# A change to a kernel

A Trainium2 kernel in Tile. Each change is traced through the code before it is run; then its result is given, and at the end why.

## The inputs

From the reference program:

~~~python
D_MODEL = 1024
BATCH = 1
SEQ = 256
DEPTH = 2
GRID_W = 64
CTX_LEN = 256
N_MIXERS = 4
N_CONV = len(range(0, DEPTH, N_MIXERS))
N_DIFF = len(range(1, DEPTH, N_MIXERS))
N_CHUNK = len(range(2, DEPTH, N_MIXERS))
N_SWA = len(range(3, DEPTH, N_MIXERS))
N_DENSE = len(range(0, DEPTH, 2))
N_MOE = len(range(1, DEPTH, 2))
HEAD_DIM = 64
ROPE_HALF = HEAD_DIM // 2
ROPE_BASE = 10000.0
Q_BLOCK = 128
DIFF_HEADS = D_MODEL // (2 * HEAD_DIM)
SWA_Q_HEADS = D_MODEL // HEAD_DIM
SWA_KV_HEADS = 4
SWA_GROUP = SWA_Q_HEADS // SWA_KV_HEADS
SWA_WINDOW = 128
CHUNK = 128
CM_WIDTH = 2 * D_MODEL
CM_GROUPS = 8
FFN_DIM = 2816
N_EXPERTS = 8
TOP_K = 2
MOE_BLOCK = 256
EPS = 1e-6
kernel_name = "hybrid_interleaved_diffusion_backbone"
~~~

The reference program's inputs, by name, type and shape:

~~~text
x: float32 [1, 256, 1024]
c: float32 [1, 1024]
ctx: float32 [1, 256, 1024]
c_ctx: float32 [1024]
ada_w: float32 [2, 1024, 6144]
ada_b: float32 [2, 6144]
norm_mix_g: float32 [2, 1024]
norm_ffn_g: float32 [2, 1024]
sc_in_w: float32 [1, 1024, 3072]
sc_conv_w: float32 [1, 3, 1024]
sc_out_w: float32 [1, 1024, 1024]
da_qkv_w: float32 [1, 1024, 3072]
da_out_w: float32 [1, 1024, 1024]
da_q_norm_g: float32 [1, 64]
da_k_norm_g: float32 [1, 64]
da_lambda: float32 [1, 4, 64]
da_sub_norm_g: float32 [1, 128]
cm_in_w: float32 [0, 1024, 4096]
cm_in_b: float32 [0, 4096]
cm_v_norm_g: float32 [0, 2048]
cm_ws: float32 [0, 8, 128, 128]
cm_bs: float32 [0, 8, 128]
cm_out_w: float32 [0, 2048, 1024]
sw_qkv_w: float32 [0, 1024, 1536]
sw_out_w: float32 [0, 1024, 1024]
sw_q_norm_g: float32 [0, 64]
sw_k_norm_g: float32 [0, 64]
sw_sink: float32 [0, 16]
ffn_w1: float32 [1, 1024, 2816]
ffn_w3: float32 [1, 1024, 2816]
ffn_w2: float32 [1, 2816, 1024]
moe_router_w: float32 [1, 1024, 8]
moe_router_b: float32 [1, 8]
moe_w1: float32 [1, 8, 1024, 2816]
moe_w3: float32 [1, 8, 1024, 2816]
moe_w2: float32 [1, 8, 2816, 1024]
~~~

## The kernel

This version passes the check below. Parts that the changes do not touch are left out, as marked.

~~~python
import math
from collections import deque
from contextlib import ExitStack
import numpy as np
import concourse.bass as bass
import concourse.tile as tile
from concourse import mybir
from concourse.masks import make_identity
from concourse._compat import with_exitstack
F32 = mybir.dt.float32
F32R = mybir.dt.float32r
BF16 = mybir.dt.bfloat16
AF = mybir.ActivationFunctionType
OP = mybir.AluOpType
AX = mybir.AxisListType
PSUM = bass.MemoryType.PSUM
P = 128
D = 1024
KT = D // P
T = 256
T2 = 2 * T
F = 2816
FT = F // P
EPS = 1e-6
U = 2048
B = U // P
GROUPS = (6, 8, 8)
ADA_PE = (0, 1, 3)
NE = 8
HV = (0, 63)
NCH = FT // 2
LAM = 0.8 - 0.6 * math.exp(-0.3)
class Loads:
    def __init__(self, nc, aps, slots):
        self.nc, self.aps, self.free, self.got, self.n = nc, aps, deque(slots), {}, 0
        self.short, self.until, self.limit = [], 0, len(aps)
    def advance(self, most=99):
        while self.free and self.n < self.limit and most:
            t = self.free.popleft()
            self.nc.sync.dma_start(t, self.aps[self.n])
            self.got[self.n] = t
            self.n += 1
            most -= 1
    def take(self, n):
        return self.got[n]
    def done(self, n):
        t = self.got.pop(n)
        if all(t is not x for x in self.short) or self.n < self.until:
            self.free.append(t)
        self.advance()
class Parts:
    def __init__(self, nc, loads, engines, slots):
        self.nc, self.loads, self.engines, self.free = nc, loads, engines, deque(slots)
        self.got, self.n, self.cur, self.spent, self.left, self.holding = {}, 0, 0, [], [], False
        self.limit, self.last_use = len(loads.aps), None
    def pump(self, most=99, between=None):
        while self.free and self.n in self.loads.got and self.n < self.limit and most:
            raw = self.loads.take(self.n)
            hi, lo = self.free.popleft()
            for c0, es in self.engines(self.n):
                if self.n in HV:
                    self.nc.vector.tensor_copy(hi[:, c0], raw[:, c0])
                else:
                    self.nc.scalar.copy(hi[:, c0], raw[:, c0])
                if between is not None:
                    between()
                for engine, c in es:
                    engine.tensor_tensor(out=lo[:, c], in0=raw[:, c], in1=hi[:, c].bitcast(F32), op=OP.subtract)
            self.loads.done(self.n)
            self.got[self.n] = hi, lo
            self.n += 1
            most -= 1
    def unit(self):
        if not self.holding:
            self.release()
        if self.cur not in self.got:
            self.pump()
        self.spent.append(self.cur)
        self.cur += 1
        return self.got[self.cur - 1]
    def __next__(self):
        if not self.left:
            hi, lo = self.unit()
            self.left = [(hi[:, b * P:(b + 1) * P], lo[:, b * P:(b + 1) * P]) for b in reversed(range(B))]
        return self.left.pop()
    def __iter__(self):
        return self
    def release(self, most=99):
        self.holding = False
        keep = [self.spent.pop()] if self.left else []
        for n in self.spent:
            self.free.append(self.got.pop(n))
        self.spent = keep
        self.pump(most)
    def give(self, n):
        for u in self.spent[:n]:
            t = self.got.pop(u)
            if t[0] is not self.last_use:
                self.free.append(t)
        self.spent = self.spent[n:]
        self.holding = bool(self.spent)
        self.pump(1)
@with_exitstack
def backbone(ctx: ExitStack, tc: tile.TileContext, i, out, stage=9):
    nc = tc.nc
    V, A, PE, PO = nc.vector, nc.scalar, nc.tensor, nc.gpsimd
    ctx.enter_context(tc.manual_schedule())
    const = ctx.enter_context(tc.tile_pool(name="const", bufs=1, reuse_waits="tile"))
    sm = ctx.enter_context(tc.tile_pool(name="sm", bufs=2, reuse_waits="tile"))
    held, temp = ExitStack(), ExitStack()
    p0 = held.enter_context(tc.tile_pool(name="p0", bufs=1, reuse_waits="tile"))
    tp = temp.enter_context(tc.tile_pool(name="tp", bufs=1, reuse_waits="tile"))
    def raw_slots(pool, n, name):
        return [pool.tile([P, U], F32, name=f"{name}{k}") for k in range(n)]
    def part_slots(pool, n, name):
        return [(pool.tile([P, U], F32R, name=f"{name}h{k}"), pool.tile([P, U], F32R, name=f"{name}l{k}")) for k in range(n)]
    units = [i["w0"][u] for u in range(49)] + [i["w1"][u] for u in range(16)]
    for e in range(NE):
        for c in range(NCH):
            units += [i["moe"][e, 3 * c], i["moe"][e, 3 * c + 1]]
            if e or c:
                e0, c0 = (e, c - 1) if c else (e - 1, NCH - 1)
                units.append(i["moe"][e0, 3 * c0 + 2])
    units.append(i["moe"][NE - 1, 3 * NCH - 1])
    ada_slots = raw_slots(const, 2, "ra")
    raws = raw_slots(const, 3, "rw")
    loads = Loads(nc, units, raws)
    ALL = slice(None)
    def engines(u):
        if u >= 69:
            return [(c, [(V, c)]) for c in (slice(0, 1024), slice(1024, U))]
        return [(ALL, [(V, ALL)])]
    slots = part_slots(const, 3, "w")
    parts = Parts(nc, loads, engines, slots)
    aloads = Loads(nc, [i["ada"][l, u] for l in range(2) for u in range(24)], ada_slots)
    def mm3(ps, wh, wl, xh, xl, first, last):
        PE.matmul(ps, wh, xh, start=first, stop=False)
        PE.matmul(ps, wh, xl, start=False, stop=False)
        PE.matmul(ps, wl, xh, start=False, stop=last)
    def mm(ps, w, hi, lo, c=slice(None), between=None):
        w = iter(w)
        for k in range(len(hi)):
            mm3(ps, *next(w), hi[k][:, c], lo[k][:, c], k == 0, k == len(hi) - 1)
            if k == 7 and between is not None:
                between()
    def half(s):
        return slice(s * T, (s + 1) * T)
    early = ExitStack()
    ctxp = early.enter_context(tc.tile_pool(name="ctxp", bufs=1, side="right", reuse_waits="tile"))
    cb = ctxp.tile([P, 2, D], F32, name="cb")
    cbf = cb.rearrange("p s d -> p (s d)")
    cT = p0.tile([P, KT, 2], F32, name="cT")
    xall = [pool.tile([P, KT, T], F32, name=f"x{n}") for n, pool in (("l", const), ("c", ctxp))]
    X = [[x[:, k] for k in range(KT)] for x in xall]
    adab = p0.tile([P, 2, 48], F32, name="adab")
    gain = p0.tile([P, 4, KT], F32, name="gain")
    convw = p0.tile([P, 3, KT], F32, name="convw")
    ones = const.tile([P, P], F32, name="ones")
    V.memset(ones, 1.0 / D)
    eps = const.tile([P, 1], F32, name="eps")
    V.memset(eps, EPS)
    one = const.tile([1, P], F32, name="one")
    V.memset(one, 1.0)
    ident = const.tile([P, P], F32, name="ident")
    make_identity(nc, ident)
    qkg = p0.tile([P, P], F32, name="qkg")
    rope = p0.tile([P, 2, 2, 2, 64], F32, name="rope")
    subg = const.tile([P, 1], F32, name="subg")
    nlam = const.tile([P, 1], F32, name="nlam")
    def attention_constants(p):
        nc.gpsimd.dma_start(qkg, i["qkg"].to_broadcast([P, P]))
        nc.gpsimd.dma_start(subg, i["subg"])
        tab = p.tile([P, 2, 2, 64], F32, name="tab")
        nc.gpsimd.dma_start(tab, i["rope"])
        lp = p.tile([P, 4, 64], F32, name="lp")
# ... lines 176 to 187 left out
        ld = p.tile([P, 2], F32, name="ld")
        for a in range(2):
            junk = p.tile([P, 64], F32, name="ljunk")
            V.scalar_tensor_tensor(junk, lp[:, 2 * a], 1.0, lp[:, 2 * a + 1], op0=OP.mult, op1=OP.mult, accum_out=ld[:, a:a + 1])
        A.activation(ld, ld, AF.Exp)
        V.tensor_tensor(out=nlam, in0=ld[:, 1:2], in1=ld[:, 0:1], op=OP.subtract)
        V.tensor_scalar(nlam, nlam, -LAM, None, op0=OP.add)
        yield
    def ada_end(l, u, m, src, ns=2):
        V.tensor_tensor(out=m[:, :, :ns], in0=src[:, :, :ns],
                        in1=adab[:, l, 2 * u:2 * u + 2, None].to_broadcast([P, 2, ns]), op=OP.add)
        if u % 12 < 8:
            g = gain[:, 2 * l + u // 12, u % 12:u % 12 + 1]
            V.tensor_scalar(m[:, 1, :ns], m[:, 1, :ns], 1.0, g, op0=OP.add, op1=OP.mult)
    def ada(l, u, ns=2):
        raw = aloads.take(24 * l + u)
        m = const.tile([P, 2, 2], F32, name=f"mod{l}_{u}")
        for a in range(2):
            for s in range(ns):
                junk = tp.tile([P, D], BF16, name="junk")
                V.scalar_tensor_tensor(junk, raw[:, a * D:(a + 1) * D], 1.0, cb[:, s], op0=OP.mult, op1=OP.mult,
                                       accum_out=m[:, a, s:s + 1])
        aloads.done(24 * l + u)
        ada_end(l, u, m, m, ns)
        return m
    def ada_pe(u):
        raw = aloads.take(u)
        ps = sps.tile([P, 2, 2], F32, name="st")
# ... lines 216 to 222 left out
        m = const.tile([P, 2, 2], F32, name=f"mod0_{u}")
        ada_end(0, u, m, ps)
        yield m
    class Squares:
        def __init__(self, pool=tp, bufs=5):
            self.acc, self.sq, self.pool, self.bufs = None, None, pool, bufs
        def put(self, x):
            new = self.pool.tile([P, T], F32, name="sq", bufs=self.bufs)
            A.activation(new, x, AF.Square)
            self.sum()
            self.sq = new
        def sum(self):
            if self.sq is not None:
                if self.acc is not None:
                    V.tensor_tensor(out=self.sq, in0=self.acc, in1=self.sq, op=OP.add)
                self.acc, self.sq = self.sq, None
            return self.acc
    def mean(acc, ps):
        PE.matmul(ps, ones, acc.sum(), start=True, stop=True)
        return ps
    def rstd(ps, s):
        rs = tp.tile([P, T], F32, name=f"rs{s}")
        A.activation(rs, ps, AF.Sqrt, bias=eps, scale=1.0)
        V.reciprocal(rs, rs)
        return rs
    def modulate(jobs):
        todo = deque()
        def low(s, t, m, hi, lo):
            V.scalar_tensor_tensor(lo[:, half(s)], t, m[:, 0, s:s + 1], hi[:, half(s)].bitcast(F32), op0=OP.add, op1=OP.subtract)
        for k, s, rs, m, hi, lo in jobs:
            t = tp.tile([P, T], F32, name="mt", bufs=5)
            V.scalar_tensor_tensor(t, X[s][k], m[:, 1, s:s + 1], rs, op0=OP.mult, op1=OP.mult)
            A.activation(hi[:, half(s)], t, AF.Identity, bias=m[:, 0, s:s + 1], scale=1.0)
            todo.append((s, t, m, hi, lo))
            if len(todo) > 2:
                low(*todo.popleft())
        for j in todo:
            low(*j)
    def gated(ps, k, g, s):
        V.scalar_tensor_tensor(X[s][k], ps, g[:, k % 2, s:s + 1], X[s][k], op0=OP.mult, op1=OP.add)
    nc.sync.dma_start(cT, i["cT"])
    start = ExitStack()
    pn = start.enter_context(tc.tile_pool(name="start", bufs=1, side="right", reuse_waits="tile"))
# ... lines 266 to 270 left out
    psc = pss.enter_context(tc.tile_pool(name="psc", bufs=1, space=PSUM, reuse_waits="tile"))
    sps = pss.enter_context(tc.tile_pool(name="pss", bufs=1, space=PSUM, reuse_waits="tile"))
    ps = [psc.tile([P, T2], F32, name=f"cb{n}") for n in range(4)]
    for n in range(4):
        PE.matmul(ps[n], one, crow[:, n * T2:(n + 1) * T2], start=True, stop=True)
    loads.limit = 1
# ... lines 277 to 281 left out
    loads.limit = 2
    loads.advance()
    aloads.advance(2)
    loads.limit = 3
# ... lines 286 to 291 left out
    def sums(s):
        c = sps.tile([P, 2], F32, name=f"st{s + 1}")
        acc = accs[s].sum()
        for t in range(2):
            PE.matmul(c[:, t:t + 1], acc[:, t * P:(t + 1) * P], ones[:, :1], start=True, stop=True)
        return c
    def root(c):
        r = sm.tile([P, 2], F32, name="col")
        A.activation(r, c, AF.Sqrt, bias=eps, scale=1.0)
        return r
    def spread_sums(s, r):
        V.reciprocal(r, r)
        pr = sps.tile([P, T], F32, name=f"st{s + 1}")
        for t in range(2):
            PE.matmul(pr[:, t * P:(t + 1) * P], r[:, t:t + 1].to_broadcast([P, P]), ident, start=True, stop=True)
        rs[s] = tp.tile([P, T], F32, name=f"rs{s}")
        A.copy(rs[s], pr)
# ... lines 309 to 321 left out
    def between():
        ms.append(next(run0))
        for s in range(2):
            spread_sums(s, r[s])
# ... lines 326 to 333 left out
    psp = l0.enter_context(tc.tile_pool(name="ps0", bufs=7, space=PSUM, reuse_waits="tile"))
    sps = l0.enter_context(tc.tile_pool(name="ps0s", bufs=1, space=PSUM, reuse_waits="tile"))
    def bank():
        return psp.tile([P, T2], F32, name="mm")
    def st():
        return sps.tile([P, T], F32, name="st")
    ah = [p0.tile([P, T2], F32R, name=f"ah{k}") for k in range(KT)]
    al = [p0.tile([P, T2], F32R, name=f"al{k}") for k in range(KT)]
    w = parts
    first = [bank() for _ in range(6)]
    def mod(k):
        modulate([(k, s, rs[s], ms[k], ah[k], al[k]) for s in range(2)])
    def main(k, between=None):
        for n, f in enumerate(first):
            mm3(f, *next(w), ah[k], al[k], k == 0, k == KT - 1)
            if n == 2 and between is not None:
                between()
# ... lines 351 to 354 left out
    parts.limit = 1
# ... lines 356 to 360 left out
    parts.limit = 2
# ... lines 362 to 370 left out
    parts.limit = 3
    parts.pump()
    loads.limit = len(units)
# ... lines 374 to 380 left out
    parts.limit = len(units)
# ... lines 382 to 386 left out
    with tc.tile_pool(name="sc", bufs=1, reuse_waits="tile") as pc:
        yp = [pc.tile([P, 2, T + 2], F32, name=f"yp{n}") for n in range(2)]
        for y in yp:
            V.memset(y, 0.0)
        uh = [pc.tile([P, T2], F32R, name=f"uh{k}") for k in range(KT)]
        ul = [pc.tile([P, T2], F32R, name=f"ul{k}") for k in range(KT)]
        def conv(j, cg, xv, bg):
            y = yp[j % 2]
            c = tp.tile([P, T2], F32, name="cs")
# ... lines 396 to 398 left out
            t = tp.tile([P, 2, T], F32, name="ct")
# ... lines 400 to 415 left out
        ps = [bank() for _ in range(4)]
# ... lines 417 to 424 left out
        def last_tiles(n, hi, lo, gates, acc, mods):
# ... lines 426 to 430 left out
            def norm(s):
                rs = rstd(mean(acc[s], st()), s)
                return [(k, s, rs, mods[k], ah[k], al[k]) for k in range(KT)]
            def add(f, m, s):
                gated(f[:, :T], m, gates[m // 2], s)
                acc[s].put(X[s][m])
# ... lines 437 to 460 left out
    with tc.tile_pool(name="ac", bufs=1, reuse_waits="tile") as pc, tc.tile_pool(name="ffn", bufs=9, reuse_waits="tile") as hp:
        consts = attention_constants(pc)
        def between():
            modulate(then())
            parts.pump(1)
        def h_tile():
            return hp.tile([P, T2], F32R, name="hh"), hp.tile([P, T2], F32R, name="hl")
        def ffn_act(p1, p3, h, c):
            g = tp.tile([P, T2], F32, name="cs")[:, c]
            A.activation(g, p1, AF.Silu)
            V.tensor_tensor(out=g, in0=p3, in1=g, op=OP.mult)
            A.copy(h[0][:, c], g)
            V.tensor_tensor(out=h[1][:, c], in0=g, in1=h[0][:, c].bitcast(F32), op=OP.subtract)
        h = [h_tile() for f in range(2)]
        ws = [[next(w) for k in range(2 * KT)] for f in range(2)]
# ... lines 476 to 513 left out
    if stage == 0:
# ... lines 515 to 517 left out
        held.close()
        early.close()
        for k in range(KT):
            nc.sync.dma_start(out[k][:, :T], X[0][k])
            nc.sync.dma_start(out[k][:, T:], X[1][k])
        return
    def bcast(col):
        return col.to_broadcast([P, P])
    def group(n, pr, ws, new):
        ps = [new() for _ in range(2)]
        for k in range(KT):
            if len(ws) == k // 4:
                ws.append(parts.unit())
            wh, wl = ws[k // 4]
            c = slice(k % 4 * T2, (k % 4 + 1) * T2)
            for p, t in zip(ps, (2 * pr, 2 * pr + 1)):
                tk = slice(t * P, (t + 1) * P)
                mm3(p, ah[k][:, tk], al[k][:, tk], wh[:, c], wl[:, c], k == 0, k == KT - 1)
            yield ps
    for k, q0 in enumerate(group(0, 0, [], bank)):
        if k == 1:
            parts.pump(1)
        elif k == 2:
            jobs = then()
        elif k == 5:
            parts.give(1)
            modulate(jobs)
    temp.close()
    early.close()
    on_right = ExitStack()
    moe = on_right.enter_context(tc.tile_pool(name="tm", bufs=1, side="right", reuse_waits="tile"))
    xt = moe.tile([P, 2, D], F32, name="xt")
    xf = moe.tile([P, KT, 2, P], F32, name="xf")
    wr = moe.tile([P, KT, NE], F32, name="wr")
    wrg = moe.tile([P, KT, NE], F32, name="wrg")
    br = moe.tile([1, NE], F32, name="br")
    shl = moe.tile([P, NE], F32, name="shl")
    nc.gpsimd.dma_start(wr, i["router"])
    nc.gpsimd.dma_start(br, i["router_b"])
    later = raw_slots(moe, 2, "rp")
    att = ExitStack()
    pa = att.enter_context(tc.tile_pool(name="at", bufs=1, side="right", reuse_waits="tile"))
    g1row = pa.tile([P, D], F32, name="g1row")
    qT = [later[0].rearrange("p (n j t) -> p n j t", n=2, j=4)[:, n] for n in range(2)]
    kT = [r.rearrange("p (j t) -> p j t", j=4) for r in ada_slots]
    flat = xall[0].rearrange("p k t -> p (k t)")
    vv = [[flat[:, t * T2:(t + 1) * T2] for t in range(4)], [later[1][:, t * T2:(t + 1) * T2] for t in range(4)]]
    proj = ExitStack()
    pq = proj.enter_context(tc.tile_pool(name="qkv", bufs=1, side="right", reuse_waits="tile"))
    def heads(a):
        return a.rearrange("p (h d) -> p h d", h=8)
    def qk_norm(ps, t, is_k):
        sq = pq.tile([P, T2], F32, name="qsq")
        A.activation(sq, ps, AF.Square)
        r = sm.tile([P, 8], F32, name="qr")
        V.tensor_reduce(r, heads(sq), axis=AX.X, op=OP.add)
        A.activation(r, r, AF.Sqrt, bias=eps, scale=1.0 / 64)
        V.reciprocal(r, r)
        x = pq.tile([P, T2], F32, name="qx", bufs=4)
        V.tensor_tensor(out=heads(x), in0=heads(ps), in1=r[:, :, None].to_broadcast([P, 8, 64]), op=OP.mult)
        if t >= 2:
            V.tensor_tensor(out=heads(x), in0=heads(x), in1=qkg[:, None, 64:].to_broadcast([P, 8, 64]), op=OP.mult)
            return x
        z = pq.tile([P, T2], F32, name="qz", bufs=2)
        xs = x.rearrange("p (h r b j) -> p h r b j", h=8, r=2, b=2)
        zs = z.rearrange("p (h r b j) -> p h r b j", h=8, r=2, b=2)
        rp = rope[:, is_k, 1, t].rearrange("p (r b j) -> p r b j", r=2, b=2)
        for r2 in range(2):
            for b in range(2):
                V.tensor_tensor(out=zs[:, :, r2, b], in0=xs[:, :, r2, 1 - b],
                                 in1=rp[:, None, r2, b].to_broadcast([P, 8, 16]), op=OP.mult)
        y = pq.tile([P, T2], F32, name="qy", bufs=2)
        V.tensor_tensor(out=heads(y), in0=heads(x), in1=rope[:, is_k, 0, t, None].to_broadcast([P, 8, 64]), op=OP.mult)
        return x, y, z
    def qk_end(a):
        if isinstance(a, tuple):
            x, y, z = a
            V.tensor_tensor(out=x, in0=y, in1=z, op=OP.add)
            return x
        return a
    def flip(x, t, dst):
        pt = bank()
        for j in range(4):
            PE.transpose(pt[:, j * P:(j + 1) * P], x[:, j * P:(j + 1) * P], ident)
        A.copy(dst[:, :, t * P:(t + 1) * P], pt.rearrange("p (n t) -> p n t", n=4))
    def gate_row(u, row, new):
        for n in range(2):
            pt = new()
            for k in range(4):
                f = 4 * n + k
                PE.matmul(pt[:, k * P:(k + 1) * P], bcast(mod1[u + f // 2][:, f % 2, 0:1]), ident, start=True, stop=True)
            A.copy(row[:, n * T2:(n + 1) * T2], pt)
    def rows():
        for k4 in range(0, KT, 4):
            for t in range(2):
                pt = bank()
                for k in range(4):
                    PE.transpose(pt[:, k * P:(k + 1) * P], X[0][k4 + k][:, t * P:(t + 1) * P], ident)
                A.copy(xt[:, t, k4 * P:(k4 + 4) * P], pt)
            yield
        gate_row(8, g1row, bank)
        yield
        pt = bank()[:, :NE]
        for k in range(KT):
            PE.matmul(pt, bcast(mod1[12 + k][:, 0, 0:1]), wr[:, k], start=k == 0, stop=False)
            PO.tensor_scalar(wrg[:, k], wr[:, k], mod1[12 + k][:, 1, 0:1], None, op0=OP.mult)
        PE.matmul(pt, one, br, start=False, stop=True)
        A.copy(shl, pt)
        yield
    order = [(1, 0), (2, 0), (2, 1), (3, 0), (3, 1), (4, 0), (4, 1)]
    prev, flips, extra = (0, 0, q0), deque(), rows()
    ws = []
    for n, pr in order:
        if pr == 0:
            parts.release()
            parts.holding = n > 1
            ws = []
        xs = []
        for k, ps in enumerate(group(n, pr, ws, bank)):
            pn_, ppr, pps = prev
            if pn_ < 4:
                if k in (1, 2):
                    xs.append(qk_norm(pps[k - 1], 2 * ppr + k - 1, pn_ > 1))
                elif k in (3, 4):
                    xs[k - 3] = qk_end(xs[k - 3])
                    flips.append((xs[k - 3], 2 * ppr + k - 3, qT[pn_] if pn_ < 2 else kT[pn_ - 2]))
            elif k in (1, 2):
                A.copy(vv[pn_ - 4][2 * ppr + k - 1], pps[k - 1])
            if k > 5 and (len(flips) > 2 or pr and n == 4):
                flip(*flips.popleft())
            if k == 5 and pr:
                parts.give(1)
            if k in (3, 5) and n > 1:
                next(extra, None)
        prev = n, pr, ps
    for t in range(2):
        A.copy(vv[0][2 + t], ps[t])
    proj.close()
    l0.close()
    pss = att.enter_context(tc.tile_pool(name="pss", bufs=2, space=PSUM, reuse_waits="tile"))
    psw = att.enter_context(tc.tile_pool(name="psw", bufs=1, space=PSUM, reuse_waits="tile"))
    pso = att.enter_context(tc.tile_pool(name="pso", bufs=1, space=PSUM, reuse_waits="tile"))
    psf = att.enter_context(tc.tile_pool(name="psf", bufs=2, space=PSUM, reuse_waits="tile"))
    aw = att.enter_context(tc.tile_pool(name="aw", bufs=1, side="right", reuse_waits="tile"))
    onh, onl = (aw.tile([P, 2, 8, P], F32R, name=f"on{n}") for n in range(2))
    oo = [xf[:, :, t] for t in range(2)]
    ss = aw.tile([P, 2, 8], F32, name="ss")
    z0 = aw.tile([P, 2, 8], F32, name="z0")
    heads16 = [(h, t) for t in range(2) for h in range(8)]
    S, E, WT = {}, {}, {}
    def scores(m):
        h, t = heads16[m]
        n, j = h // 4, h % 4
        ps = S[m] = pss.tile([P, 2, T2], F32, name="sc")
        for a in range(2):
            r = slice(64 * a, 64 * a + 64)
            PE.matmul(ps[:, a], qT[n][r, j, t * P:(t + 1) * P], kT[n][r, j], start=True, stop=True)
    def top(m):
        mx = sm.tile([P, 2], F32, name="mx")
        V.tensor_reduce(mx, S[m], axis=AX.X, op=OP.max)
        V.tensor_scalar(mx, mx, -0.125, None, op0=OP.mult)
        return mx
    def soft(m, mx):
        h, t = heads16[m]
        e = E[m] = aw.tile([P, 2, T2], F32, name="e", bufs=3)
        z1 = sm.tile([P, 1], F32, name="z1")
        for a in range(2):
            A.activation(e[:, a], S[m][:, a], AF.Exp, bias=mx[:, a:a + 1], scale=0.125,
                         accum_out=z1 if a else z0[:, t, h:h + 1])
        return z1
    def weigh(m, z1):
        h, t = heads16[m]
        r = sm.tile([P, 1], F32, name="zr")
        V.reciprocal(r, z1)
        V.scalar_tensor_tensor(r, z0[:, t, h:h + 1], nlam, r, op0=OP.mult, op1=OP.mult)
        V.scalar_tensor_tensor(E[m][:, 0], E[m][:, 1], r, E[m][:, 0], op0=OP.mult, op1=OP.add)
    def turn(m):
        pt = psw.tile([P, T2], F32, name="wt")
        for b in range(4):
            PE.transpose(pt[:, b * P:(b + 1) * P], E[m][:, 0, b * P:(b + 1) * P], ident)
        WT[m] = aw.tile([P, T2], F32, name="wT", bufs=3)
        A.copy(WT[m], pt)
    def value(m):
        h, t = heads16[m]
        ps = pso.tile([P, P], F32, name="o")
        for b in range(4):
            PE.matmul(ps, WT[m][:, b * P:(b + 1) * P], vv[h // 4][b][:, h % 4 * P:(h % 4 + 1) * P], start=b == 0, stop=b == 3)
        junk = aw.tile([P, P], F32, name="ojunk")
        A.activation(junk, ps, AF.Square, accum_out=ss[:, t, h:h + 1])
        A.copy(oo[t][:, h], ps)
    def subnorm(t, h0, h1):
        c = (slice(None), t, slice(h0, h1))
        q = sm.tile([P, 8], F32, name="sq8")[:, :h1 - h0]
        V.tensor_tensor(out=q, in0=z0[c], in1=z0[c], op=OP.mult)
        V.scalar_tensor_tensor(q, q, EPS * P, ss[c], op0=OP.mult, op1=OP.add)
        A.activation(q, q, AF.Sqrt, scale=1.0 / P)
        V.reciprocal(q, q)
        V.tensor_tensor(out=oo[t][:, h0:h1], in0=oo[t][:, h0:h1], in1=q[:, :, None].to_broadcast([P, h1 - h0, P]), op=OP.mult)
    def sub_t(t, h0, h1):
        pt = psw.tile([P, T2], F32, name="wt").rearrange("p (h q) -> p h q", h=4)[:, :h1 - h0]
        for h in range(h0, h1):
            PE.transpose(pt[:, h - h0], oo[t][:, h], ident)
        A.activation(onh[:, t, h0:h1], pt, AF.Identity, scale=subg)
        V.scalar_tensor_tensor(onl[:, t, h0:h1], pt, subg, onh[:, t, h0:h1].bitcast(F32), op0=OP.mult, op1=OP.subtract)
    wo = []
    def outp(ps, t, h, ns=range(2)):
        wh, wl = wo[h // 2]
        for n in ns:
            c = slice(h % 2 * D + n * T2, h % 2 * D + (n + 1) * T2)
            mm3(ps[n], onh[:, t, h], onl[:, t, h], wh[:, c], wl[:, c], h == 0, h == 7)
    def filler():
        parts.release(1)
        parts.holding = True
        ws = []
        for pr in range(2):
            for k, ps in enumerate(group(5, pr, ws, lambda: psf.tile([P, T2], F32, name="mm"))):
                if k == 2:
                    parts.pump(1)
                yield
            for t in range(2):
                A.copy(vv[1][2 * pr + t], ps[t])
    def routing(p):
        iota = p.tile([P, 2, P], F32, name="iota")
        PO.iota(iota.rearrange("p a s -> p (a s)"), pattern=[[1, 2 * P]], base=1, channel_multiplier=0,
                allow_small_or_imprecise_dtypes=True)
        tri = p.tile([P, P], BF16, name="tri")
        PO.memset(tri, 1.0)
        PO.affine_select(out=tri, in_=tri, pattern=[[1, P]], compare_op=OP.is_gt, fill=0.0, base=0, channel_multiplier=-1)
        onesb = p.tile([P, P], BF16, name="onesb")
        PO.memset(onesb, 1.0)
        low = p.tile([P, NE, NE], F32, name="low")
        PO.memset(low, 1.0)
        PO.affine_select(out=low, in_=low, pattern=[[1, NE], [-1, NE]], compare_op=OP.is_gt, fill=0.0, base=0, channel_multiplier=0)
        f = {n: p.tile([P, 2, NE], F32, name=n) for n in ("lg", "rank", "posp", "gate")}
        f["sel"] = p.tile([P, 2, NE], BF16, name="sel")
        f["gt"], f["eq"] = (p.tile([P, NE, NE], F32, name=n) for n in ("gt", "eq"))
        f["ms"], f["mx"] = (p.tile([P, 2], F32, name=n) for n in ("ms", "mx"))
        f["ms2"] = p.tile([P, 2, 2], F32, name="ms2")
        f["cnt"] = p.tile([P, 1 + NE], F32, name="cnt")
        f["cnti"] = p.tile([P, 1 + NE], mybir.dt.int32, name="cnti")
        return f | {"iota": iota, "tri": tri, "onesb": onesb, "low": low}
    fill, zs = filler(), {}
    out0 = None
    more = ExitStack()
    for m in range(19):
        if m < 16:
            scores(m)
        if 0 <= m - 3:
            value(m - 3)
        if 0 <= m - 2 < 16:
            turn(m - 2)
        if m < 16:
            mx = top(m)
        if 0 <= m - 1 < 16:
            weigh(m - 1, zs.pop(m - 1))
        if m < 16:
            zs[m] = soft(m, mx)
        if m < 6:
            for _ in range(3 if m < 5 else 2):
                next(fill, None)
        if m == 6:
            parts.release(1)
            held.close()
            pm = more.enter_context(tc.tile_pool(name="more", bufs=1, reuse_waits="tile"))
            parts.free.extend(part_slots(pm, 1, "x"))
            parts.last_use, xlo = parts.free[-1]
            parts.holding = True
            nh, nl = ([pm.tile([P, D], F32R, name=n), parts.last_use[:, c * D:(c + 1) * D]] for c, n in enumerate(("nh", "nl")))
            small = routing(pm)
            oh = [pm.tile([P, 2, P], F32R, name=f"oh{t}") for t in range(2)]
        if m in (7, 8, 9):
            parts.pump(1)
        if m == 11:
            subnorm(0, 0, 8)
        if m == 13:
            sub_t(0, 0, 4)
        if m == 14:
            sub_t(0, 4, 8)
        if m == 14:
            wo = [parts.unit() for _ in range(4)]
            out0 = [psf.tile([P, T2], F32, name="mm") for _ in range(2)]
        if m > 14:
            outp(out0, 0, m - 14 - 1)
        loads.free.extend({11: ada_slots[:1], 14: [flat], 15: ada_slots[1:] + later[:1], 18: later[1:]}.get(m, []))
        loads.advance()
        if m == 17:
            subnorm(1, 0, 6)
    subnorm(1, 6, 8)
    sub_t(1, 0, 4)
    for h in range(18 - 14, 8):
        outp(out0, 0, h)
    r = small
    def residual(t, n, ps):
        c = slice(n * T2, (n + 1) * T2)
        y = aw.tile([P, T2], F32, name="wT", bufs=3)
        V.tensor_tensor(out=y, in0=ps, in1=g1row[:, c], op=OP.mult)
        V.tensor_tensor(out=xt[:, t, c], in0=xt[:, t, c], in1=y, op=OP.add)
    def route_x(t, n):
        pt = pss.tile([P, 2, T2], F32, name="sc")[:, 0]
        for k in range(4):
            PE.transpose(pt[:, k * P:(k + 1) * P], xt[:, t, (4 * n + k) * P:(4 * n + k + 1) * P], ident)
        V.tensor_copy(xf[:, 4 * n:4 * n + 4, t], pt.rearrange("p (k q) -> p k q", k=4))
        junk = aw.tile([P, T2], F32, name="wT", bufs=3)
        A.activation(junk, xt[:, t, n * T2:(n + 1) * T2], AF.Square, accum_out=r["ms2"][:, t, n:n + 1])
    def route_n(t):
        ms = r["ms"][:, t:t + 1]
        V.tensor_tensor(out=ms, in0=r["ms2"][:, t, 0:1], in1=r["ms2"][:, t, 1:2], op=OP.add)
        A.activation(ms, ms, AF.Sqrt, bias=eps, scale=1.0 / D)
        V.reciprocal(ms, ms)
        A.activation(nh[t], xt[:, t], AF.Identity, scale=ms)
    def route_l(t):
        ms = r["ms"][:, t:t + 1]
        for n in range(2):
            c = slice(n * T2, (n + 1) * T2)
            V.scalar_tensor_tensor(nl[t][:, c], xt[:, t, c], ms, nh[t][:, c].bitcast(F32), op0=OP.mult, op1=OP.subtract)
    lps = {}
    def logits(t, n):
        if n == 0:
            lps[t] = pso.tile([P, NE], F32, name="o")
        for k in range(4 * n, 4 * n + 4):
            PE.matmul(lps[t], xf[:, k, t], wrg[:, k], start=k == 0, stop=k == KT - 1)
    def route(t):
        lg, sel = r["lg"][:, t], r["sel"]
        V.scalar_tensor_tensor(lg, lps[t], r["ms"][:, t:t + 1], shl, op0=OP.mult, op1=OP.add)
        by, of = lg[:, None].to_broadcast([P, NE, NE]), lg[:, :, None].to_broadcast([P, NE, NE])
        V.tensor_tensor(out=r["eq"], in0=by, in1=of, op=OP.is_equal)
        V.tensor_tensor(out=r["gt"], in0=by, in1=of, op=OP.is_gt)
        V.tensor_tensor(out=r["eq"], in0=r["eq"], in1=r["low"], op=OP.mult)
        V.tensor_tensor(out=r["gt"], in0=r["gt"], in1=r["eq"], op=OP.add)
        V.tensor_reduce(r["rank"][:, t], r["gt"], axis=AX.X, op=OP.add)
        V.tensor_scalar(sel[:, t], r["rank"][:, t], 2.0, None, op0=OP.is_lt)
        pp = pso.tile([P, NE], F32, name="o")
# ... lines 850 to 852 left out
        V.scalar_tensor_tensor(r["posp"][:, t], pp, 1.0, sel[:, t], op0=OP.add, op1=OP.mult)
    def onehot(t, pr, part):
        for n in range(2):
            e = 2 * pr + n
            V.tensor_scalar(oh[t][:, n], r["iota"][:, part], r["posp"][:, t, e:e + 1], None, op0=OP.is_equal)
# ... lines 858 to 860 left out
    out1 = pss.tile([P, 2, T2], F32, name="sc")
# ... lines 862 to 894 left out
    for _ in range(2):
# ... lines 896 to 900 left out
    px = fin.enter_context(tc.tile_pool(name="px", bufs=1, side="right", reuse_waits="tile"))
# ... lines 902 to 904 left out
    def gates():
        lg, mx, sel = r["lg"], r["mx"], r["sel"]
        pp = psg.tile([P, NE], F32, name="g")
# ... lines 908 to 910 left out
        V.tensor_reduce(mx, lg, axis=AX.X, op=OP.max)
        V.tensor_tensor(out=lg, in0=lg, in1=mx[:, :, None].to_broadcast([P, 2, NE]), op=OP.subtract)
        A.activation(lg, lg, AF.Exp)
        V.tensor_tensor(out=lg, in0=lg, in1=sel, op=OP.mult)
        V.tensor_reduce(mx, lg, axis=AX.X, op=OP.add)
        V.reciprocal(mx, mx)
        V.tensor_tensor(out=r["gate"], in0=lg, in1=mx[:, :, None].to_broadcast([P, 2, NE]), op=OP.mult)
        V.tensor_reduce(r["cnt"][:, 0:1], r["cnt"][:, 1:], axis=AX.X, op=OP.max)
        V.tensor_copy(r["cnti"], r["cnt"])
    def gather():
        xs = [[xlo[:, b * D:(b + 1) * D].rearrange("p (k s) -> p k s", k=KT) for b in range(2)],
              [px.tile([P, KT, P], F32R, name=f"xs{b}", bufs=2) for b in range(2)]]
        late = None
        def low(x, k):
            for n in range(2):
                V.tensor_tensor(out=xs[n][1][:, k], in0=x[:, n], in1=xs[n][0][:, k].bitcast(F32), op=OP.subtract)
        for k in range(KT):
            ps = psg.tile([P, T], F32, name="g")
# ... lines 929 to 932 left out
            x = px.tile([P, 2, P], F32, name="gx", bufs=2)
# ... lines 934 to 943 left out
    def returns(pr):
        ps = psg.tile([P, 2, T], F32, name="g")
# ... lines 946 to 948 left out
        back = px.tile([P, 2, T], F32R, name="back")
        A.copy(back, ps)
        ps = psg.tile([P, 2], F32, name="g")
# ... lines 952 to 955 left out
        gs = px.tile([P, 2], F32, name="gs", bufs=2)
        V.tensor_copy(gs, ps)
        return back, gs
    def up(ps, xs, h, w, ks=range(4)):
        for k in ks:
            c = slice(k * T2, (k + 1) * T2)
            mm3(ps, xs[0][:, 4 * h + k], xs[1][:, 4 * h + k], w[0][:, c], w[1][:, c], h == k == 0, h == 1 and k == 3)
    def act(ps):
        g = px.tile([P, T], F32, name="ga")
        A.activation(g, ps[:, :T], AF.Silu)
        V.tensor_tensor(out=g, in0=ps[:, T:], in1=g, op=OP.mult)
        return g
    def hidden(g):
        pt = pst.tile([P, T], F32, name="ht")
        for f in range(2):
            PE.transpose(pt[:, f * P:(f + 1) * P], g[:, f * P:(f + 1) * P], ident)
        hh = px.tile([P, T], F32R, name="hh")
        hl = px.tile([P, T], F32R, name="hl")
        A.copy(hh, pt)
        V.tensor_tensor(out=hl, in0=pt, in1=hh.bitcast(F32), op=OP.subtract)
        return hh, hl
    def down(y, h, w, first, last):
        for f, n in ((0, 0), (1, 0), (0, 1), (1, 1)):
            b = slice(f * P, (f + 1) * P)
            c = slice(f * D + n * T2, f * D + (n + 1) * T2)
            mm3(y[n], h[0][:, b], h[1][:, b], w[0][:, c], w[1][:, c], first and f == 0, last and f == 1)
    def weighted(y, g):
        yh, yl = ([px.tile([P, T2], F32R, name=f"{a}{n}") for n in range(2)] for a in ("yh", "yl"))
        for n in range(2):
            A.activation(yh[n], y[n], AF.Identity, scale=g)
        for n in range(2):
            V.scalar_tensor_tensor(yl[n], y[n], g, yh[n].bitcast(F32), op0=OP.mult, op1=OP.subtract)
        return list(zip(yh, yl))
    def spread(n, w, back):
        for k in range(4 * n, 4 * n + 4, 2):
            ps = psg.tile([P, 2, T], F32, name="g")
            for j in range(2):
                c = slice((k + j) % 4 * P, ((k + j) % 4 + 1) * P)
                for b in range(2):
                    PE.matmul(ps[:, j], w[b][:, c], back, start=b == 0, stop=b == 1)
            for j in range(2):
                x = xf[:, k + j].rearrange("p t q -> p (t q)")
                V.scalar_tensor_tensor(x, ps[:, j], mod1[20 + k // 2][:, j, 0:1], x, op0=OP.mult, op1=OP.add)
    def write(n):
        for k in range(0, 4, 2):
            nc.sync.dma_start(out[n][:, k * T:(k + 2) * T], xf[:, 4 * n + k:4 * n + k + 2].rearrange("p k t q -> p (k t q)"))
    psg = fin.enter_context(tc.tile_pool(name="psg", bufs=2, space=PSUM, reuse_waits="tile"))
    psy = fin.enter_context(tc.tile_pool(name="psy", bufs=1, space=PSUM, reuse_waits="tile"))
    psh = fin.enter_context(tc.tile_pool(name="psh", bufs=2, space=PSUM, reuse_waits="tile"))
    pst = fin.enter_context(tc.tile_pool(name="pst", bufs=2, space=PSUM, reuse_waits="tile"))
    def acc():
        return [psy.tile([P, T2], F32, name=f"y{n}") for n in range(2)]
# ... lines 1008 to 1010 left out
    parts.holding = True
    last, res, parted = None, None, deque()
    for e in range(NE):
        for c in range(NCH):
            n, pr = e % 2, e // 2
            ps = psh.tile([P, T2], F32, name="h13")
# ... lines 1017 to 1060 left out
    _, count = nc.values_load_multi_w_load_instructions(r["cnti"][:1], min_val=0, max_val=T,
                                                        skip_runtime_bounds_check_because="counts of 256 tokens")
    with tc.If(count[0] > P):
        for e in range(NE):
            with tc.If(count[1 + e] > P):
# ... lines 1066 to 1072 left out
                for c in range(NCH):
# ... lines 1074 to 1080 left out
                    ps = psh.tile([P, T2], F32, name="h13")
# ... lines 1082 to 1091 left out
def _tiles(w):
    k, m = w.shape
    return w.reshape(k // P, P, m // P, P).transpose(2, 0, 1, 3)
def _units(blocks):
    n = len(blocks) // B
    return np.ascontiguousarray(blocks.reshape(n, B, P, P).transpose(0, 2, 1, 3)).reshape(n, P, U)
# ... lines 1098 to 1104 left out
    order = pair + list(range(16, 24)) + [24 + p for p in pair] + list(range(40, 48))
# ... lines 1106 to 1125 left out
    qkv = a["da_qkv_w"][0].reshape(2, 4, P, 6, T2).transpose(3, 0, 2, 1, 4).reshape(12, P, U)
# ... lines 1127 to 1144 left out
def kernel(**inputs):
    import concourse.bacc as bacc
    from concourse.bass_utils import run_bass_kernel_spmd
    arrays = lay_out(inputs)
    nc = bacc.Bacc("TRN2", target_bir_lowering=False, num_devices=1)
    args = {n: nc.dram_tensor(n, v.shape, mybir.dt.from_np(v.dtype), kind="ExternalInput").ap() for n, v in arrays.items()}
    y = nc.dram_tensor("y", (2, P, D), F32, kind="ExternalOutput").ap()
    with tile.TileContext(nc) as tc:
        backbone(tc, args, y)
    r = run_bass_kernel_spmd(nc, [arrays], core_ids=[0])
    return np.ascontiguousarray(r.results[0]["y"].reshape(2, P, 4, T).transpose(3, 0, 2, 1)).reshape(1, T, D)
~~~

## The check

Each version is built for the chip and then run in the instruction-level simulator with its race detector on. The run must end, and the outputs must be finite and agree with the reference within bounds. A version can fail by a data race, a semaphore race, a deadlock, NaN or inf, wrong values, a read of memory that it has not written, or a refusal by the build. The simulator fills memory that was never written with NaN and refuses most reads of bytes that still belong to an earlier tile. Tile gives a tile its slot at its first write; tiles of one tag take their slots in the order in which the code first writes them, while other ready work may be reordered; a deadlock over slots is found when the kernel is built.

## Change 1, to the kernel above

~~~diff
--- before.py
+++ after.py
@@ -114,7 +114,7 @@
         return [pool.tile([P, U], F32, name=f"{name}{k}") for k in range(n)]
     def part_slots(pool, n, name):
         return [(pool.tile([P, U], F32R, name=f"{name}h{k}"), pool.tile([P, U], F32R, name=f"{name}l{k}")) for k in range(n)]
-    units = [i["w0"][u] for u in range(49)] + [i["w1"][u] for u in range(16)]
+    units = [i["w0"][u] for u in range(49)] + [i["w1"][2 * n + u] for n in (0, 2, 4, 1, 3, 5, 6, 7) for u in range(2)]
     for e in range(NE):
         for c in range(NCH):
             units += [i["moe"][e, 3 * c], i["moe"][e, 3 * c + 1]]
@@ -523,24 +523,32 @@
         return
     def bcast(col):
         return col.to_broadcast([P, P])
-    def group(n, pr, ws, new):
-        ps = [new() for _ in range(2)]
-        for k in range(KT):
-            if len(ws) == k // 4:
-                ws.append(parts.unit())
-            wh, wl = ws[k // 4]
-            c = slice(k % 4 * T2, (k % 4 + 1) * T2)
-            for p, t in zip(ps, (2 * pr, 2 * pr + 1)):
-                tk = slice(t * P, (t + 1) * P)
-                mm3(p, ah[k][:, tk], al[k][:, tk], wh[:, c], wl[:, c], k == 0, k == KT - 1)
-            yield ps
-    for k, q0 in enumerate(group(0, 0, [], bank)):
-        if k == 1:
-            parts.pump(1)
-        elif k == 2:
+    after = deque()
+    def follow():
+        for a in list(after):
+            if next(a, after) is after:
+                after.remove(a)
+    def project(n, ts, new):
+        ws = []
+        for t in ts:
+            ps = new()
+            tk = slice(t * P, (t + 1) * P)
+            for k in range(KT):
+                if len(ws) == k // 4:
+                    ws.append(parts.unit())
+                wh, wl = ws[k // 4]
+                c = slice(k % 4 * T2, (k % 4 + 1) * T2)
+                mm3(ps, ah[k][:, tk], al[k][:, tk], wh[:, c], wl[:, c], k == 0, k == KT - 1)
+                if t == ts[0] and k == 2:
+                    parts.pump(1)
+                elif t == ts[-1] and k == 5:
+                    parts.give(1)
+                yield t, k, ps
+    q0 = {}
+    for t, k, q0[t] in project(0, (0, 1), bank):
+        if t == 0 and k == 4:
             jobs = then()
-        elif k == 5:
-            parts.give(1)
+        elif t == 1 and k == 3:
             modulate(jobs)
     temp.close()
     early.close()
@@ -563,43 +571,63 @@
     flat = xall[0].rearrange("p k t -> p (k t)")
     vv = [[flat[:, t * T2:(t + 1) * T2] for t in range(4)], [later[1][:, t * T2:(t + 1) * T2] for t in range(4)]]
     proj = ExitStack()
-    pq = proj.enter_context(tc.tile_pool(name="qkv", bufs=1, side="right", reuse_waits="tile"))
+    pq = proj.enter_context(tc.tile_pool(name="qkv", bufs=1, reuse_waits="tile"))
     def heads(a):
         return a.rearrange("p (h d) -> p h d", h=8)
-    def qk_norm(ps, t, is_k):
+    def normed(n, t, ps, new):
+        is_k = n // 2
         sq = pq.tile([P, T2], F32, name="qsq")
         A.activation(sq, ps, AF.Square)
-        r = sm.tile([P, 8], F32, name="qr")
-        V.tensor_reduce(r, heads(sq), axis=AX.X, op=OP.add)
-        A.activation(r, r, AF.Sqrt, bias=eps, scale=1.0 / 64)
-        V.reciprocal(r, r)
-        x = pq.tile([P, T2], F32, name="qx", bufs=4)
+        yield
+        r, m, e = (pq.tile([P, 8], F32, name=f"q{a}", bufs=2) for a in "rme")
+        V.tensor_reduce(m, heads(sq), axis=AX.X, op=OP.add)
+        V.tensor_scalar(m, m, 1.0 / 64, EPS, op0=OP.mult, op1=OP.add)
+        A.activation(r, m, AF.Ln)
+        A.activation(r, r, AF.Exp, scale=-0.5)
+        yield
+        V.scalar_tensor_tensor(e, m, -0.5, r, op0=OP.mult, op1=OP.mult)
+        V.tensor_tensor(out=e, in0=e, in1=r, op=OP.mult)
+        V.scalar_tensor_tensor(r, e, 1.5, r, op0=OP.add, op1=OP.mult)
+        yield
+        x = pq.tile([P, T2], F32, name="qx", bufs=3)
         V.tensor_tensor(out=heads(x), in0=heads(ps), in1=r[:, :, None].to_broadcast([P, 8, 64]), op=OP.mult)
+        yield
         if t >= 2:
             V.tensor_tensor(out=heads(x), in0=heads(x), in1=qkg[:, None, 64:].to_broadcast([P, 8, 64]), op=OP.mult)
-            return x
-        z = pq.tile([P, T2], F32, name="qz", bufs=2)
-        xs = x.rearrange("p (h r b j) -> p h r b j", h=8, r=2, b=2)
-        zs = z.rearrange("p (h r b j) -> p h r b j", h=8, r=2, b=2)
-        rp = rope[:, is_k, 1, t].rearrange("p (r b j) -> p r b j", r=2, b=2)
-        for r2 in range(2):
+        else:
+            z, y = (pq.tile([P, T2], F32, name=a) for a in ("qz", "qy"))
+            xs = x.rearrange("p (h r b j) -> p h r b j", h=8, r=2, b=2)
+            zs = z.rearrange("p (h r b j) -> p h r b j", h=8, r=2, b=2)
+            rp = rope[:, is_k, 1, t].rearrange("p (r b j) -> p r b j", r=2, b=2)
             for b in range(2):
-                V.tensor_tensor(out=zs[:, :, r2, b], in0=xs[:, :, r2, 1 - b],
-                                 in1=rp[:, None, r2, b].to_broadcast([P, 8, 16]), op=OP.mult)
-        y = pq.tile([P, T2], F32, name="qy", bufs=2)
-        V.tensor_tensor(out=heads(y), in0=heads(x), in1=rope[:, is_k, 0, t, None].to_broadcast([P, 8, 64]), op=OP.mult)
-        return x, y, z
-    def qk_end(a):
-        if isinstance(a, tuple):
-            x, y, z = a
+                V.tensor_tensor(out=zs[:, :, :, b], in0=xs[:, :, :, 1 - b],
+                                in1=rp[:, None, :, b].to_broadcast([P, 8, 2, 16]), op=OP.mult)
+            yield
+            V.tensor_tensor(out=heads(y), in0=heads(x), in1=rope[:, is_k, 0, t, None].to_broadcast([P, 8, 64]), op=OP.mult)
             V.tensor_tensor(out=x, in0=y, in1=z, op=OP.add)
-            return x
-        return a
-    def flip(x, t, dst):
-        pt = bank()
+        for _ in range(5):
+            yield
+        dst = kT[n - 2] if is_k else qT[n]
+        pt = new()
         for j in range(4):
             PE.transpose(pt[:, j * P:(j + 1) * P], x[:, j * P:(j + 1) * P], ident)
         A.copy(dst[:, :, t * P:(t + 1) * P], pt.rearrange("p (n t) -> p n t", n=4))
+    def kept(n, t, ps):
+        A.copy(vv[n - 4][t], ps)
+        yield
+    def projections(ns, new, flips):
+        for n in ns:
+            ts = range(2 if n < 2 else 4)
+            parts.release(1)
+            parts.holding = True
+            for t, k, ps in project(n, ts, new):
+                follow()
+                if k == KT - 1:
+                    after.append(normed(n, t, ps, flips) if n < 4 else kept(n, t, ps))
+                yield
+        while after:
+            follow()
+            yield
     def gate_row(u, row, new):
         for n in range(2):
             pt = new()
@@ -624,46 +652,23 @@
         PE.matmul(pt, one, br, start=False, stop=True)
         A.copy(shl, pt)
         yield
-    order = [(1, 0), (2, 0), (2, 1), (3, 0), (3, 1), (4, 0), (4, 1)]
-    prev, flips, extra = (0, 0, q0), deque(), rows()
-    ws = []
-    for n, pr in order:
-        if pr == 0:
-            parts.release()
-            parts.holding = n > 1
-            ws = []
-        xs = []
-        for k, ps in enumerate(group(n, pr, ws, bank)):
-            pn_, ppr, pps = prev
-            if pn_ < 4:
-                if k in (1, 2):
-                    xs.append(qk_norm(pps[k - 1], 2 * ppr + k - 1, pn_ > 1))
-                elif k in (3, 4):
-                    xs[k - 3] = qk_end(xs[k - 3])
-                    flips.append((xs[k - 3], 2 * ppr + k - 3, qT[pn_] if pn_ < 2 else kT[pn_ - 2]))
-            elif k in (1, 2):
-                A.copy(vv[pn_ - 4][2 * ppr + k - 1], pps[k - 1])
-            if k > 5 and (len(flips) > 2 or pr and n == 4):
-                flip(*flips.popleft())
-            if k == 5 and pr:
-                parts.give(1)
-            if k in (3, 5) and n > 1:
-                next(extra, None)
-        prev = n, pr, ps
-    for t in range(2):
-        A.copy(vv[0][2 + t], ps[t])
-    proj.close()
+    after.append(normed(0, 0, q0[0], bank))
+    extra = rows()
+    for k, _ in enumerate(projections((2, 4), bank, bank)):
+        if k == 4:
+            after.append(normed(0, 1, q0[1], bank))
+        if k % 6 == 5:
+            next(extra, None)
     l0.close()
     pss = att.enter_context(tc.tile_pool(name="pss", bufs=2, space=PSUM, reuse_waits="tile"))
     psw = att.enter_context(tc.tile_pool(name="psw", bufs=1, space=PSUM, reuse_waits="tile"))
     pso = att.enter_context(tc.tile_pool(name="pso", bufs=1, space=PSUM, reuse_waits="tile"))
     psf = att.enter_context(tc.tile_pool(name="psf", bufs=2, space=PSUM, reuse_waits="tile"))
     aw = att.enter_context(tc.tile_pool(name="aw", bufs=1, side="right", reuse_waits="tile"))
-    onh, onl = (aw.tile([P, 2, 8, P], F32R, name=f"on{n}") for n in range(2))
     oo = [xf[:, :, t] for t in range(2)]
     ss = aw.tile([P, 2, 8], F32, name="ss")
     z0 = aw.tile([P, 2, 8], F32, name="z0")
-    heads16 = [(h, t) for t in range(2) for h in range(8)]
+    heads16 = [(4 * n + j, t) for n in range(2) for t in range(2) for j in range(4)]
     S, E, WT = {}, {}, {}
     def scores(m):
         h, t = heads16[m]
@@ -725,17 +730,6 @@
         for n in ns:
             c = slice(h % 2 * D + n * T2, h % 2 * D + (n + 1) * T2)
             mm3(ps[n], onh[:, t, h], onl[:, t, h], wh[:, c], wl[:, c], h == 0, h == 7)
-    def filler():
-        parts.release(1)
-        parts.holding = True
-        ws = []
-        for pr in range(2):
-            for k, ps in enumerate(group(5, pr, ws, lambda: psf.tile([P, T2], F32, name="mm"))):
-                if k == 2:
-                    parts.pump(1)
-                yield
-            for t in range(2):
-                A.copy(vv[1][2 * pr + t], ps[t])
     def routing(p):
         iota = p.tile([P, 2, P], F32, name="iota")
         PO.iota(iota.rearrange("p a s -> p (a s)"), pattern=[[1, 2 * P]], base=1, channel_multiplier=0,
@@ -756,27 +750,31 @@
         f["cnt"] = p.tile([P, 1 + NE], F32, name="cnt")
         f["cnti"] = p.tile([P, 1 + NE], mybir.dt.int32, name="cnti")
         return f | {"iota": iota, "tri": tri, "onesb": onesb, "low": low}
-    fill, zs = filler(), {}
+    fill, zs = projections((1, 3, 5), lambda: psf.tile([P, T2], F32, name="mm"), lambda: psw.tile([P, T2], F32, name="wt")), {}
     out0 = None
     more = ExitStack()
+    def pull(n):
+        for _ in range(n):
+            next(fill, None)
     for m in range(19):
         if m < 16:
             scores(m)
-        if 0 <= m - 3:
-            value(m - 3)
-        if 0 <= m - 2 < 16:
-            turn(m - 2)
+        pull(3)
         if m < 16:
             mx = top(m)
         if 0 <= m - 1 < 16:
             weigh(m - 1, zs.pop(m - 1))
         if m < 16:
             zs[m] = soft(m, mx)
-        if m < 6:
-            for _ in range(3 if m < 5 else 2):
-                next(fill, None)
-        if m == 6:
+        if 0 <= m - 3:
+            value(m - 3)
+        pull(3)
+        if 0 <= m - 2 < 16:
+            turn(m - 2)
+        pull(2 if m < 10 else 99)
+        if m == 10:
             parts.release(1)
+            proj.close()
             held.close()
             pm = more.enter_context(tc.tile_pool(name="more", bufs=1, reuse_waits="tile"))
             parts.free.extend(part_slots(pm, 1, "x"))
@@ -785,26 +783,27 @@
             nh, nl = ([pm.tile([P, D], F32R, name=n), parts.last_use[:, c * D:(c + 1) * D]] for c, n in enumerate(("nh", "nl")))
             small = routing(pm)
             oh = [pm.tile([P, 2, P], F32R, name=f"oh{t}") for t in range(2)]
-        if m in (7, 8, 9):
+            po = att.enter_context(tc.tile_pool(name="on", bufs=1, reuse_waits="tile"))
+            onh, onl = (po.tile([P, 2, 8, P], F32R, name=f"on{n}") for n in range(2))
+        if m in (11, 12, 13):
             parts.pump(1)
-        if m == 11:
+        if m == 14:
             subnorm(0, 0, 8)
-        if m == 13:
-            sub_t(0, 0, 4)
-        if m == 14:
-            sub_t(0, 4, 8)
-        if m == 14:
             wo = [parts.unit() for _ in range(4)]
             out0 = [psf.tile([P, T2], F32, name="mm") for _ in range(2)]
-        if m > 14:
-            outp(out0, 0, m - 14 - 1)
-        loads.free.extend({11: ada_slots[:1], 14: [flat], 15: ada_slots[1:] + later[:1], 18: later[1:]}.get(m, []))
+        if m == 15:
+            sub_t(0, 0, 4)
+            sub_t(0, 4, 8)
+        if m > 15:
+            for h in range(2 * (m - 16), 2 * (m - 15)):
+                outp(out0, 0, h)
+        loads.free.extend({7: ada_slots[:1], 10: [flat], 15: ada_slots[1:] + later[:1], 18: later[1:]}.get(m, []))
         loads.advance()
         if m == 17:
             subnorm(1, 0, 6)
     subnorm(1, 6, 8)
     sub_t(1, 0, 4)
-    for h in range(18 - 14, 8):
+    for h in range(6, 8):
         outp(out0, 0, h)
     r = small
     def residual(t, n, ps):
~~~

### Trace

1. Hunks in order.
- `units`: the `w1` units come in projection order 0,2,4,1,3,5,6,7, two units each, at indices 49 to 64.
- `group` becomes `project`, one token tile at a time. `after`/`follow` are added, and `then()` and `modulate` move to t=0,k=4 and t=1,k=3.
- Pool `qkv` moves to the left side. `normed` and `kept` are generators with tags qsq(1), qr/qm/qe(2), qx(3), qz(1), qy(1), and the rstd becomes Ln, Exp and a Newton step.
- The main loop runs `projections((2, 4), ...)` before attention. The rest runs as `fill` over n=1,3,5 inside it.
- `heads16` becomes n-major. `onh`/`onl` leave `aw` for a left pool `on` at m=10.
- Inside the m loop `value`, `turn`, `subnorm`, `sub_t`, `outp`, `loads.free`, `proj.close` and `held.close` move.

2. Weight order. `i["w1"][2 * n + u] for n in (0, 2, 4, 1, 3, 5, 6, 7)` gives 49,50 for n=0; 51,52 for n=2; 53,54 for n=4; 55,56 for n=1; 57,58 for n=3; 59,60 for n=5; 61–64 for the output weights. Consumption is 0, then (2,4), then (1,3,5), then `wo`. The count stays 16, so the `u >= 69` test and the MoE indices do not move.

3. Can a weight slot be freed before its last matmul? In `project`, `ws[0]` serves k 0–3 of every t. `give(1)` runs at the last t, k=5, after `ws[0]`'s last read at k=3. It drops only the oldest spent unit, which here is `ws[0]` if `holding` is true. For n≥1, `parts.holding = True` is printed. For n=0 the flag is set in omitted lines; the old group also took a second unit at k=4 and gave one at k=5 while still reading the second, with the same unit calls.
First trip after n=0: spent=[50], `release(1)` frees it, and got becomes {51,52,53}. Project n=2 spends 51 and 52, `give` frees 51 for 54, and the next `release(1)` frees 52 for 55. Every unit is present when requested. For n=5 the end is: give → 62, release at m=10 → 63.

4. Slot x at m=10. After `release(1)` free is empty, so `parts.free[-1]` is x. The pump at m=11 puts 64 in it, and `wo` at m=14 finds 61–64 in `got`. `loads.done` advances the raw queue at each pump, so raws follow.

5. The first rows of work. `for t, k, q0[t] in project(...)` assigns t before `q0[t]`, so both banks are kept. Tiles t=0,1 read only columns 0–255 of `ah`/`al`. The moved `modulate(jobs)` fills the other half before K tile 2 reads it, or, if the jobs touched the first half, the old position at k=5 would have clashed too. The body of `then` is left out. `temp.close()` still follows `modulate`.

6. Can `normed` run out of slots in program order? For t<2 it takes 11 `follow` calls: square at 1, m/r at 2, Newton at 3, x at 4, z at 5, y and sum at 6, flip at 11. For t≥2 it takes 10. Normed(0,0) starts at yield 0, (0,1) at 5, (2,0) at 8, (2,1) at 16. x lives over 3–10, 8–15 and 11–18, so at most two are live of three. z/y occupy 4–5, 9–10 and 12–13, so one buffer suffices. qr/qm/qe occupy 1–3, 6–8 and 9–11. qsq occupies 0–1, 5–6 and 8–9. No tile waits for a later release.

7. PSUM. `psf` has two buffers: the bank of t is last read at follow 4, and the next tile on that bank starts after follow 8. `psw` has one buffer; each flip, turn and `sub_t` writes and evacuates it before the next request. The pools sum to 4+1+1+2=8 banks, unchanged. `l0.close()` comes after `while after` has drained.

8. Arithmetic and operands. e = -0.5·m·r², then r = (e+1.5)·r, is one Newton step towards m^-0.5 with m = sum/64+EPS, the same quantity as before. It also damps Ln/Exp table error. The Trainium skill's ScalarE page lists both Ln and Exp as functions. The merged rotation uses [P,8,2,16]: partitions plus three free dims. The skill's DVE scalar page describes tensor_tensor as three 3-D patterns and the SBUF page carries the partitions as a separate channel count, so it fits. `is_k = n // 2` is 0 or 1 for n<4.

9. Does V overwrite X[0] too early? `flat` is `xall[0]`. `rows()` transposes X[0] at yields 5 and 11 and finishes at 23. `kept(4,0,...)` first writes at yield 40. Closed by `if k % 6 == 5`.

10. Fill deadlines. Each m pulls 3+3+2=8. n=1 covers pulls 1–16, n=3 17–48, n=5 49–80. Normed(3,3), queued at 48, flips at 58; `scores(8)` comes after 64. `kept(5,3)` runs at pull 81, in m=10; `value(8)` is at m=11. `scores(0)` reads qT[0] and kT[0], drained before the loop.

11. Attention order. E has three buffers: soft(m) follows turn(m-3) of iteration m-1, and m-2, m-1, m are live. z1 of m-1 is read by `weigh` before soft(m). WT is read by value(m-3) before turn(m-2) writes. S has two buffers: scores(m) follows soft(m-2).

12. Returned raw slots. m=7: kT[0], last read by scores(7). m=10: `flat`, last read by value(7), issued before the extension. m=15: kT[1] and qT, last read by scores(15). m=18: later[1], value(15). All reads precede the loads in program order and are tracked.

13. Output side. t=0 heads sit at 0–3 and 8–11; `subnorm(0, 0, 8)` at m=14 follows value(11). `sub_t` at m=15 precedes `outp` of h=0,1 at m=16; then 2,3, then 4,5, and `range(6, 8)` closes it. At m=17, value(14) has covered t=1 heads 0–6, so `subnorm(1, 0, 6)` is covered; heads 6,7 follow after the loop.

14. Pools. Left stack at m=10: const, sm, p0, qkv. `proj.close()` precedes `held.close()`, then `more`, then `on`. The last users of ah/al, rope and qkg are done after `pull(99)`. `on` sits above `more`, and `att` unwinds it first; the line closing `att` is left out. Space: qkv falls from 18 KiB to about 12 KiB and `aw` loses 16 KiB while p0 is alive; after m=10 the same 16 KiB simply moves sides.

15. Weighing: no fault was followed to a failure. The riskiest new access is V written over X[0] and later recycled as a raw slot; yields 23 versus 40 and value(7) before the m=10 extension close it. The residual risk lies in omitted `att` closing and `then`. The forecast is a pass.

Verdict before the run: it passes the check (chance of passing: 82 in 100).

### Result

The version passed the check.

## Why change 1 passed

A near version deadlocked:

~~~text
DeadlockException: Deadlock detected!
Tile qz_4455 (needed by I-4457, InstTensorTensor from kernel.py::601) is waiting for a slot of tag 'qz' (without tag= or offset=, a tile's tag is its name) of pool 'qkv' (bufs=1); all of that tag's slots are held by qz_4451.
If the tiles on a line above must be live at the same time, raise bufs= for their tag or give some of them another tag.
  line 1148, in kernel: with tile.TileContext(nc) as tc:
~~~

From that version to this one:

~~~diff
--- before.py
+++ after.py
@@ -583,5 +583,7 @@
         V.tensor_reduce(m, heads(sq), axis=AX.X, op=OP.add)
         V.tensor_scalar(m, m, 1.0 / 64, EPS, op0=OP.mult, op1=OP.add)
-        V.tensor_scalar(r, m, -0.5, None, op0=OP.pow)
+        A.activation(r, m, AF.Ln)
+        A.activation(r, r, AF.Exp, scale=-0.5)
+        yield
         V.scalar_tensor_tensor(e, m, -0.5, r, op0=OP.mult, op1=OP.mult)
         V.tensor_tensor(out=e, in0=e, in1=r, op=OP.mult)
@@ -651,8 +653,9 @@
         A.copy(shl, pt)
         yield
-    for t in range(2):
-        after.append(normed(0, t, q0[t], bank))
+    after.append(normed(0, 0, q0[0], bank))
     extra = rows()
     for k, _ in enumerate(projections((2, 4), bank, bank)):
+        if k == 4:
+            after.append(normed(0, 1, q0[1], bank))
         if k % 6 == 5:
             next(extra, None)
~~~

The tightest place is `qz` and `qy`, cut from `bufs=2` to one buffer each in `normed`. A `qz` tile is written in one `follow()` and last read in the next, by `V.tensor_tensor(out=x, in0=y, in1=z, op=OP.add)`. Both instructions are on Vector.

In the near version `for t in range(2): after.append(normed(0, t, q0[t], bank))` made two generators step together. One `follow()` therefore issued the first tile's rotation and then the second's, before the first's add. The second write needed the slot that the add frees, and that add stood behind it on the same engine. The message fits: `qz_4455`, needed by `InstTensorTensor`, waits while `qz_4451` holds the only slot. That these are tiles t=1 and t=0 is likely, since the message does not name them. `qsq` also has one buffer, but its writer is on Scalar and its reader on Vector, so the same order need not close a cycle there.

Here `if k == 4:` appends the second generator after follow 4. Counting from 0, the `qz` pairs fall in follows 4–5, 9–10 and, for projection 2's first tile, 12–13. Later tiles start 8 apart. The added `yield` lengthens every generator alike and does not separate them. The slot rule comes from the check's text and the message; the order comes from the code.

On a chip. No chip run of this version is shown, and a pass in the simulator leaves that open.

The trace in hindsight. Step 6 decided it: "z/y occupy 4–5, 9–10 and 12–13, so one buffer suffices", and a recount agrees. It did not say that a lockstep start would deadlock on Vector.

The unit sequence in step 3, the eight banks in step 7, yields 23 and 40 in step 9, and pulls 58, 64 and 81 in step 10 all recount.

Step 5 leaned on the old position of `modulate(jobs)` and on the left-out body of `then`. Step 3 relied on the unseen `holding` flag for projection 0, and step 14 on the unseen closing of `att`. The pass settles these three doubts for the simulator. Step 15 picked the V writes over X[0] as riskiest, while the near version broke at `qz`.

To carry over. When generators that share one-buffer tags are advanced in turn, count the steps at which each writes and last reads the tile, the first ones started included. Under `tc.manual_schedule()`, if writer and last reader are on the same engine, the next writer must be issued after that read.
